# Modulated block: gated depthwise convolution, then squared-ReLU MLP with gated residuals

A Trainium2 kernel in Tile, and a series of changes to it. Each change is traced through the code, then its result is given.

The kernel runs one block over 256 tokens of width 2048: a modulated RMS norm, a gated input projection, a 31-tap depthwise convolution with normalisation, an output projection, and a second modulated norm with a squared-ReLU MLP. Most weights stream in on `nc.sync`, largely in the sequence of the list `order`; `top_up` issues the loads and `take` asserts that each key is used in the sequence of `order`. `split_w` divides each weight given to it into a float32r `hi` part (ScalarE) and a `lo` part (GpSimd or VectorE), six slots each, and TensorE sums the products in PSUM. The convolution is shared among VectorE taps, products made on ScalarE and summed on GpSimd and, for the tiles in `PE_TILES`, matmuls with `diag` tiles over shifted copies in `wide`. Tile tracks the data dependences and slots, while `tc.issue_after` adds order edges on one engine.

## The inputs

The reference program's inputs, by name, type and shape:

~~~text
x: float32 [1, 256, 2048]
c: float32 [1, 2048]
norm1_g: float32 [1, 2048]
norm2_g: float32 [1, 2048]
mod_w: float32 [1, 2048, 12288]
mod_b: float32 [1, 12288]
mlp_w1: float32 [1, 2048, 8192]
mlp_w2: float32 [1, 8192, 2048]
conv_w_in: float32 [1, 2048, 4096]
conv_b_in: float32 [1, 4096]
conv_dw_w: float32 [1, 31, 2048]
conv_dw_b: float32 [1, 2048]
conv_ln_g: float32 [1, 2048]
conv_ln_b: float32 [1, 2048]
conv_w_out: float32 [1, 2048, 2048]
conv_b_out: float32 [1, 2048]
moba_w_qkv: float32 [0, 2048, 6144]
moba_q_g: float32 [0, 128]
moba_k_g: float32 [0, 128]
moba_w_o: float32 [0, 2048, 2048]
fox_w_in: float32 [0, 2048, 8208]
fox_b_f: float32 [0, 16]
fox_q_g: float32 [0, 128]
fox_k_g: float32 [0, 128]
fox_w_o: float32 [0, 2048, 2048]
~~~

## The kernel

This version passes the check below. Parts that the changes do not touch are left out, as marked.

~~~python
from contextlib import ExitStack
from itertools import chain
import concourse.bass as bass
import concourse.tile as tile
from concourse import mybir
from concourse._compat import with_exitstack
F32 = mybir.dt.float32
F32R = mybir.dt.float32r
AF = mybir.ActivationFunctionType
ALU = mybir.AluOpType
PSUM = bass.MemoryType.PSUM
P = 128
T = 256
D = 2048
KT = D // P
FF = 4 * D
QUARTERS = FF // D
TAPS = 31
PAD = TAPS - 1
EPS = 1e-6
VEC = {}
_at = 0
for _name, _n in (
    ("c", KT), ("n1g", KT), ("n2g", KT), ("modb", 6 * KT), ("pick", 4), ("b_in", 2 * KT),
    ("dwb", KT), ("lng", KT), ("lnb", KT), ("b_out", KT), ("dww", KT * TAPS), ("ident", P), ("fold", 2 * P), ("same", 32),
):
    VEC[_name] = _at
    _at += _n
NVEC = _at
SH1, SC1, G1, SH2, SC2, G2 = range(6)
GROUPS = [[4 * w + b for b in range(4)] for w in (G1, SC2)]
ROWS = [nb for g in GROUPS for nb in g]
COLS = [w * KT + k for k in range(KT) for w in (SC1, SH1)]
COLS += [w * KT + k for w in (SH2, G2) for k in range(KT)]
RAW = 5
FIRST = 4
PE_TILES = (0, 1, 2, 10, 12, 14, 15)
POOL_TILE = 9
CONV_AT = {9: (0,), 10: (1,), 11: (2,), 12: (10,), 14: (12,), 15: (14,)}
PAIRS_AT = {9: 4, 10: 4, 11: 4, 12: 4}
ADVANCE = {7: 24, 8: 34, 9: 34, 10: 34, 11: 34, 12: 32, 13: 37, 14: 99}
SHIFT = 2
COPY_AT = {8: 0, 9: 1, 10: 2, 11: 10, 13: 12}
LAST_TAPS = 6
PADDING = 960
UNSHIFTED = 7
LATE_IN = [0] * 8 + [4, 4, 4, 4, 3, 4, 1, 8]
LATE_OUT = [2, 1, 2, 2, 2, 2, 1, 1]
SHIFTS = 2
SCALED_ON_DVE = range(2, 6)
ROOM = 6
COLS_IN = 3
HI_ON_DVE = (2, 5)
COLS_FIRST = 1
ROWS_EARLY = slice(0, 2)
ROWS_IN_HL = slice(2, 6)
URGENT = 400
HELD = 8
EARLY_U = 5
UNSCALED = 2
K_OUTER = [("out", 0), ("up", 0, 1)]
SIDE = 14
ON_DVE = [(("in", HELD, 0), 0), (("out", 0, 1), 1)]
SPLIT_STEPS = range(KT - 4, KT)
SPLIT_LOADS = [("col", w * KT + k) for k in SPLIT_STEPS for w in (SC1, SH1)] + [("first", KT - 1)]
POOLED = [("out", i) for i in range(6)]
IN_PSUM = range(1, 6)
GATES = [(2, 3)] + [(0, 2)] * 6
CHUNKS = 8
AHEAD = 5
NATIVE_AT_FIRST = [("U", 0), ("U", 1), ("B", 0)]
SUM_BY_DMA = ("U", 0)
SLOTS = [(0, name) for name in "PRCAQB"] + [(1, "P"), (0, "U")] + [(1, name) for name in "RCAQBU"]
SUMS = {"R": "C", "Q": "A", "U": "B"}
PLACES = [[(5, (0, 0, 0)), (14, (0, 0, 1)), (21, (0, 1)), (28, (0, 2))]]
PLACES += [[(7, (c - 1, 3)), (14, (c, 0)), (21, (c, 1)), (28, (c, 2))] for c in range(1, CHUNKS - 1)]
PLACES[-1] += [(28, (CHUNKS - 2, 3))]
PLACES += [[(0, (CHUNKS - 1, n)) for n in range(4)]]
@with_exitstack
def conv_block(ctx: ExitStack, tc: tile.TileContext, x, vec, dwq, c_row, mod_r, mod_c, w_first, w_in, w_out, w1, w2, out):
    nc = tc.nc
    const = ctx.enter_context(tc.tile_pool(name="const", bufs=1))
    wts = ctx.enter_context(tc.tile_pool(name="wts", bufs=1))
    acts = ctx.enter_context(tc.tile_pool(name="acts", bufs=1))
    scratch = ctx.enter_context(tc.tile_pool(name="scratch", bufs=1, space=bass.MemoryType.DRAM))
    tmp = ctx.enter_context(tc.tile_pool(name="tmp", bufs=2))
    ps = ctx.enter_context(tc.tile_pool(name="ps", bufs=2, space=PSUM))
    soon = VEC["dww"]
    v = const.tile([P, soon], F32, name="v")
    cond = const.tile([P, KT, P], F32, name="cond")
    nc.scalar.dma_start(cond[0:1], c_row)
    nc.scalar.dma_start(v, vec[:, 0:soon])
    early_scope = tc.tile_pool(name="early", bufs=1)
    early = early_scope.__enter__()
    v2 = early.tile([P, NVEC - soon], F32, name="v2")
    dwq_sb = early.tile([P, 32 * len(PE_TILES)], F32, name="dwq_sb")
    def col(name, j=0, n=1):
        at = VEC[name] + j
        return v[:, at : at + n] if at < soon else v2[:, at - soon : at - soon + n]
    ubufs = [early.tile([P, PAD + T + 1], F32, name=f"u{i}") for i in range(EARLY_U)]
    start_scope = tc.tile_pool(name="start", bufs=1)
    start_pool = start_scope.__enter__()
    xs = start_pool.tile([P, KT, T], F32, name="x0")
    for i in range(2):
        nc.sync.dma_start(xs[:, 8 * i : 8 * i + 8, :], x[:, 8 * i : 8 * i + 8, :])
    both_eps = const.tile([P, 2], F32, name="eps")
    eps, eps4 = both_eps[:, 0:1], both_eps[:, 1:2]
    nc.gpsimd.memset(eps, EPS)
    nc.gpsimd.memset(eps4, 4.0 * EPS)
    ones = const.tile([P, P], F32, name="ones")
    nc.gpsimd.memset(ones, 1.0)
    c_silu = const.tile([P, KT], F32, name="c_silu")
    def clear_ends(ub):
        nc.gpsimd.memset(ub[:, 0:PAD], 0.0)
        nc.gpsimd.memset(ub[:, PAD + T :], 0.0)
    for ub in ubufs:
        clear_ends(ub)
    for i in range(2):
        p = ps.tile([P, 2, 2 * T], F32, name="mm", bufs=2)
# ... lines 120 to 126 left out
    modc = const.tile([P, 6 * KT], F32, name="modc")
# ... lines 128 to 130 left out
    amps = {w: const.tile([P, KT], F32, name=f"amp{w}") for w in (SC1, SC2)}
    warm = const.tile([P, 2], F32, name="warm")
    other = warm[:, 1:2]
    def table(func, after):
        nc.scalar.activation(warm[:, 0:1], after, func)
    table(AF.Abs_reciprocal_sqrt, cond[:, KT - 1, 0:1])
    def urgent():
        return tc.high_priority(offset=URGENT)
    HALF = KT // 2
# ... lines 140 to 144 left out
    order = []
    waiting = {"raw": 0, "first": 0, "vec": 0, "x": 0, "hl": 0, "early": 0}
    room = {"raw": RAW + 1, "first": FIRST + 1, "vec": 1, "x": 0, "hl": 0, "early": 2}
    rows_in_hl = []
    rows_early = []
    todo = []
    def source(key):
        kind = key[0]
        if kind == "mod":
            return mod_r[ROWS.index(key[1]), key[2]]
        if kind == "col":
            return mod_c[COLS.index(key[1])]
        if kind == "first":
            return w_first[key[1]]
        if kind == "in":
            return w_in[key[1] + key[2] * KT]
        if kind == "out":
            return w_out[2 * key[1] + key[2]]
        if kind == "up":
            return w1[key[1], key[2], key[3]]
        if kind == "down":
            return w2[key[1], key[2], key[3]]
        if kind == "x":
            return x
        return vec[:, soon:]
    def home(key):
        return key[0] if key[0] in ("first", "x", "vec") else "hl" if key in rows_in_hl else "early" if key in rows_early else "raw"
    def top_up():
        while todo and waiting[home(todo[0])] < room[home(todo[0])]:
# ... lines 174 to 176 left out
            if tag == "raw":
                raw[key] = wts.tile([P, KT, P], F32, name="raw", bufs=RAW)
            elif tag == "first":
                raw[key] = start_pool.tile([P, 2 * HELD, P], F32, name="first", bufs=FIRST)
            elif tag == "hl":
                raw[key] = [
                    acts.tile([P, 2, 2 * T], F32R, name="hl", bufs=HALF).bitcast(F32).rearrange("p a (k n) -> p (a k) n", n=P)
                    for _ in range(2)
                ]
            elif tag == "early":
                raw[key] = cp.tile([P, KT, P], F32, name="early", bufs=2)
            elif tag == "x":
                raw[key] = x_pool.tile([P, KT, T], F32, name="x1")
            else:
                raw[key] = v2
                with tc.issue_after(state["load"].ins):
                    state["load"] = nc.sync.dma_start(dwq_sb, dwq)
            with tc.issue_after(state["load"].ins) if "load" in state else ExitStack():
                if tag == "hl":
                    first_half = nc.sync.dma_start(raw[key][0], source(key)[:, 0:HALF])
                    with tc.issue_after(first_half.ins):
                        state["load"] = nc.sync.dma_start(raw[key][1], source(key)[:, HALF:])
                elif key in SPLIT_LOADS or key[0] == "down" or key[0] == "up" and key[1:3] not in [(0, n) for n in range(4)]:
                    first_half = nc.sync.dma_start(raw[key][:, 0:HALF], source(key)[:, 0:HALF])
                    with tc.issue_after(first_half.ins):
                        state["load"] = nc.sync.dma_start(raw[key][:, HALF:], source(key)[:, HALF:])
                else:
                    state["load"] = nc.sync.dma_start(raw[key], source(key))
    def take(key):
        assert order[state["used"]] == key, (order[state["used"]], key)
        state["used"] += 1
        waiting[home(key)] -= 1
        top_up()
        return raw.pop(key)
    def split_w(key, engine, only=(0, 1)):
        w = unsplit.pop(key) if key in unsplit else take(key)
        if key == ("up", 0, 0, 0):
            shown[key] = w
        halves = parts.setdefault(key, [])
        for h in only:
            ks = slice(h * HALF, (h + 1) * HALF)
            hi = wts.tile([P, HALF, P], F32R, name="hi", bufs=6)
            lo = wts.tile([P, HALF, P], F32R, name="lo", bufs=6)
            with tc.issue_after(state["silu"]) if key == ("out", 1, 1) else tc.issue_after(state["hi_end"]) if key == ("up", 0, 1, 0) else tc.issue_after(state["guessed"]) if key == ("up", 0, 1, 1) else tc.issue_after(state["act_copied"]) if key == ("out", 1, 0) else tc.issue_after(state["scaled"] if key[2] == 0 else state["hi_end"]) if key[0] == "out" and key[1] > 1 else ExitStack():
                state["w_hi"] = nc.scalar.activation(hi, w[:, ks, :], AF.Copy).ins
            by = nc.vector if (key, h) in ON_DVE else engine
            if key == ("up", 0, 0, 1):
                lows_due.append((lo, w[:, ks, :], hi))
                halves.append((hi, lo))
                continue
            with tc.issue_after(state["e_end"]) if key[0] == "out" and engine is nc.vector else ExitStack():
                end = by.tensor_tensor(lo, w[:, ks, :], hi.bitcast(F32), op=ALU.subtract)
            if by is nc.gpsimd:
                state["pool"] = end.ins
            halves.append((hi, lo))
    def split_act(dst, src, on_act=True):
        if on_act:
            state["hi_end"] = nc.scalar.activation(dst[:, :, 0:T], src, AF.Copy).ins
        else:
            nc.vector.tensor_copy(dst[:, :, 0:T], src)
        state["lo_end"] = nc.vector.tensor_tensor(dst[:, :, T : 2 * T], src, dst[:, :, 0:T].bitcast(F32), op=ALU.subtract).ins
    def mm(p, c, key, acts_of, ks=range(KT), merged=False):
        halves = parts[key]
        for k in ks:
            hi, lo = halves[k // HALF]
            m = acts_of[k // 2][:, k % 2, :]
            if merged:
                out_p, begin, end = p[:, c, 0:T], k == 0, k == KT - 1
                w = hi[:, k % HALF, :]
                nc.tensor.matmul(out_p, w, m[:, 0:T], start=begin, stop=False)
                nc.tensor.matmul(out_p, w, m[:, T : 2 * T], start=False, stop=False)
                state["mm_end"] = nc.tensor.matmul(out_p, lo[:, k % HALF, :], m[:, 0:T], start=False, stop=end)
                continue
            nc.tensor.matmul(p[:, c, :], hi[:, k % HALF, :], m, start=(k == 0), stop=(k == KT - 1))
            state["mm_end"] = nc.tensor.matmul(
                p[:, c, T : 2 * T], lo[:, k % HALF, :], m[:, 0:T], start=False, stop=(k == KT - 1),
                skip_group_check=True,
            )
# ... lines 255 to 276 left out
    def three(p, x_parts, w_parts, begin, end, grouped=True):
        (x_hi, x_lo), (w_hi, w_lo) = x_parts, w_parts
        nc.tensor.matmul(p, x_hi, w_hi, start=begin, stop=False, skip_group_check=not grouped)
        nc.tensor.matmul(p, x_hi, w_lo, start=False, stop=False, skip_group_check=not grouped)
        state["three_end"] = nc.tensor.matmul(p, x_lo, w_hi, start=False, stop=end, skip_group_check=not grouped)
    def turn(k2):
        b = two()
        nc.vector.transpose(b.rearrange("p a t -> p (a t)"), pair_of(xs, k2).rearrange("p c (a j) -> p a c j", j=32))
        nc.sync.dma_start(turned[k2].rearrange("g i f -> (g i) f"), b.rearrange("p a t -> p (a t)"))
    last_on = {}
    def ordered(engine, op):
        with tc.issue_after(last_on[engine]) if engine in last_on else ExitStack():
            last_on[engine] = op().ins
    def on_dve_next(call, *args, **kw):
        ordered("dve", lambda: call(*args, **kw))
    def on_act_next(*args, **kw):
        ordered("act", lambda: nc.scalar.activation(*args, **kw))
    def flip(dst, src):
        on_dve_next(nc.vector.transpose, dst, src)
    def store_blocks(t, b):
        flat = scratch.tile([4, 32, 4, P], F32, name="flat", bufs=4)
        ordered("act", lambda: nc.scalar.dma_start(flat.rearrange("a i g m -> (a i) (g m)"), b))
        return flat
    def load_blocks(w, flat, by):
        engine = nc.scalar if by == "act" else nc.gpsimd
        ordered(by, lambda: engine.dma_start(w.rearrange("p (a m) -> p a m", a=4), flat.rearrange("a i g m -> (i g) a m")))
    def square_relu(w):
        on_act_next(w, w, AF.Relu)
        on_act_next(w, w, AF.Square)
    def views(dst, t, w):
        hi, lo = [dst[:, :, n : n + P].rearrange("p k (a n) -> p k a n", a=4) for n in (t * P, T + t * P)]
        return hi, lo, w.rearrange("p (a k n) -> p k a n", a=4, k=4)
    def u_high(dst, t, w):
        hi, _, src = views(dst, t, w)
        on_act_next(hi, src, AF.Copy)
    def u_low(dst, t, w):
        hi, lo, src = views(dst, t, w)
        on_dve_next(nc.vector.tensor_tensor, lo, src, hi.bitcast(F32), op=ALU.subtract)
    def new_u(chunk):
        if chunk == CHUNKS - 1:
            return mp.tile([P, 4, 2 * T], F32R, name="s", bufs=5)
        return mp.tile([P, 4, 2 * T], F32R, name="u2", bufs=2)
    def flat_two():
        return two().rearrange("p a t -> p (a t)")
    def split(hi, lo, src):
        nc.scalar.activation(hi, src, AF.Copy)
        nc.vector.tensor_tensor(lo, src, hi.bitcast(F32), op=ALU.subtract)
# ... lines 324 to 326 left out
            def block(t, kh):
                return xs[:, HALF * kh + 4 * part : HALF * kh + 4 * part + 4, P * t : P * t + P]
            def keep(name, src):
                split(*[combos[name][:, 4 * part : 4 * part + 4, n : n + P] for n in (0, P)], src)
# ... lines 331 to 339 left out
    PLACE_OF = {"A": (0, 0), "B": (0, 1), "U": (1, 1), "P": (1, 0)}
    def quad_key(chunk, s, name):
        q, h = divmod(chunk, 2)
        return ("up", q, 4 * h + "ABPC".index(name), s)
    def left_of(name, k):
        if name in combos:
            return [combos[name][:, k, n : n + P] for n in (0, P)]
        t, kh = PLACE_OF[name]
        at = HALF * kh + k
        return [hl[at // 2][:, at % 2, n : n + P] for n in (t * P, T + t * P)]
    def whole_of(ev, k):
        _, chunk, name, s, a = ev
        t, kh = PLACE_OF[name]
        return xs[:, HALF * kh + k, t * P : t * P + P]
    def native(ev):
        return ev[0] == "slot" and ev[2:4] in NATIVE_AT_FIRST and ev[1] == 1
    def down_order(chunk):
        return (0, 1) if chunk == 0 else (1, 0)
# ... lines 358 to 383 left out
    def needs_sum(j):
        if j < len(events) and events[j][0] == "slot" and events[j][2] in "RU" and events[j][4] == 0:
            if events[j][1] > 1 and events[j][2:4] == SUM_BY_DMA:
                return []
            return [quad_key(events[j][1], events[j][3], SUMS[events[j][2]])]
        return []
    held_raw = {}
    def raw_of(key):
        if key not in held_raw:
            held_raw[key] = take(key)
        return held_raw[key]
    def script():
        seen = set()
        def fresh(keys):
            keys = [k for k in keys if k not in seen]
            seen.update(keys)
            return keys
# ... lines 401 to 438 left out
    def prepare(j):
        prepare_high(j)
        prepare_low(j)
    prepared = {}
    def prepare_high(j):
# ... lines 444 to 446 left out
        with urgent():
# ... lines 448 to 450 left out
            if not whole:
                hi = wts.tile([P, HALF, P], F32R, name="hi", bufs=6)
                lo = wts.tile([P, HALF, P], F32R, name="lo", bufs=6)
# ... lines 454 to 469 left out
    def fetch():
        tile_of = mp.tile([P, 4, 512], F32, name="s", bufs=5)
# ... lines 472 to 480 left out
    def mlp():
        tt = nc.vector.tensor_tensor
        whole = ps.tile([P, 2, 2 * T], F32, name="mm", bufs=2)
        spare = ps.tile([P, 2, 2 * T], F32, name="mm", bufs=2)
        accs = [ps_two().rearrange("p a t -> p (a t)") for _ in range(2)]
        banks = {"A": whole[:, 0, :], "R": whole[:, 1, :], "P": accs[0], "U": accs[0], "Q": accs[1]}
        banks["B"], banks["C"] = [ps.tile([P, 512], F32, name=name, bufs=1) for name in ("small", "row")]
# ... lines 488 to 490 left out
        def at_tick(j, *fns):
            tasks.setdefault(j, []).extend(fns)
# ... lines 493 to 500 left out
        def y_at(n, t, cs):
            return y[:, 512 * (2 * n + t) + cs.start : 512 * (2 * n + t) + cs.stop]
        def preload(job):
            for t, cs, p in sums_of(job):
                on_act_next(p, y_at(job[1], t, cs), AF.Copy)
        def dve(*args, **kw):
            return lambda: on_dve_next(tt, *args, **kw)
        def turn(j, ticks, dst, t, b, w, by="act"):
            stored, loaded, relu, high, low = ticks
            at_tick(j + stored, lambda: flats.append(store_blocks(t, b)))
# ... lines 511 to 514 left out
        def u_of(chunk, g):
            def tile_of():
                if u2[chunk][g] is None:
                    u2[chunk][g] = new_u(chunk)
                return u2[chunk][g]
            return tile_of
        def after_slot(j, chunk, name):
            def late(usual, at_end):
                return [usual if chunk < CHUNKS - 1 else at_end]
# ... lines 524 to 590 left out
        def spread_gates(row, begin, end):
            flipped = x_pool.tile([P, 32], F32, name="flipped")
            on_dve_next(nc.vector.transpose, flipped, modc[:, 4 * KT : 6 * KT])
            n = (end - begin) // 2
            gates = scratch.tile([1, 2 * n * P], F32, name=f"gates{begin}")
# ... lines 596 to 601 left out
        def finish_y(n, t, cs, p):
            s = y_at(n, t, cs)
            at_d = slice(512 * n + cs.start, 512 * n + cs.stop)
            on_dve_next(tt, s, p, gate_row[:, at_d], op=ALU.mult)
            on_dve_next(tt, s, s, residual[n, t][:, cs], op=ALU.add)
            nc.sync.dma_start(out[:, t, at_d], s)
# ... lines 608 to 610 left out
        for j, ev in enumerate(events):
# ... lines 612 to 623 left out
            if ev == ("slot", CHUNKS - 1, "A", 1, 1):
                gate_row = mp.tile([P, D], F32, name="s", bufs=5)
# ... lines 626 to 636 left out
    def mod_chunk(nb, kg):
# ... lines 638 to 641 left out
        if begin:
            mod_finish()
            row_ps.append(ps.tile([P, 512], F32, name="row", bufs=1))
# ... lines 645 to 650 left out
        if end:
            r = tmp.tile([P, 512], F32, name="rowsb", bufs=1)
# ... lines 653 to 655 left out
    def shift_row(w):
        row_ps.append(ps.tile([P, 512], F32, name="row", bufs=1))
        for k in range(KT):
            g = k % 4
            nc.tensor.matmul(
                row_ps[0][32 * g : 32 * g + 32, 0:P], shz[:, k, :], w[:, k, :], start=(k < 4), stop=(k >= KT - 4),
            )
    def fold_shift():
        r = tmp.tile([P, 512], F32, name="rowsb", bufs=1)
        p = ps.tile([P, 512], F32, name="row", bufs=1)
# ... lines 666 to 679 left out
    def mod_finish():
        while pending:
            ats, nj, r = pending.pop(0)
            n = len(ats)
            p = ps.tile([P, 512], F32, name="row", bufs=1)
# ... lines 685 to 692 left out
    def mod_col_halves(at):
# ... lines 694 to 696 left out
        for h in range(2):
            ks = slice(h * HALF, (h + 1) * HALF)
            in_order(lambda: nc.vector.scalar_tensor_tensor(
                w[:, ks, :], w[:, ks, :], 1.0, cond[:, ks, :], op0=ALU.mult, op1=ALU.mult, accum_out=accs[h]
            ))
        in_order(lambda: nc.vector.scalar_tensor_tensor(
            accs[0], accs[0], other, col("modb", at), op0=ALU.add, op1=ALU.add
        ))
        if which in amps:
            in_order(lambda: nc.vector.tensor_tensor(amps[which][:, k : k + 1], accs[0], col("n1g", k), op=ALU.mult))
    def mod_col(at):
        w = take(("col", at)).rearrange("p k n -> p (k n)")
        which, k = divmod(at, KT)
        acc = modc[:, at : at + 1]
        if which == SH2 and "cond" in state:
            n = HALF * P
            for half, total in zip(state["cond"], (acc, rest2[:, k : k + 1])):
                nc.vector.scalar_tensor_tensor(w[:, 0:n], w[:, 0:n], 1.0, half, op0=ALU.mult, op1=ALU.mult, accum_out=total)
                w = w[:, n:]
            return
        with tc.issue_after(state["e_end"]) if "e_end" in state else ExitStack():
            nc.vector.scalar_tensor_tensor(w, w, 1.0, cb, op0=ALU.mult, op1=ALU.mult, accum_out=acc)
        if which in amps:
            return nc.vector.scalar_tensor_tensor(
                amps[which][:, k : k + 1], acc, col("modb", at), col("n1g", k), op0=ALU.add, op1=ALU.mult
            )
        elif which != SH2:
            return mod_bias(at, 1, acc)
    def mods(keys):
        for key in keys:
            if key[0] == "mod":
                mod_chunk(*key[1:])
            else:
                mod_col(key[1])
    def mcol(which, k):
        return modc[:, which * KT + k : which * KT + k + 1]
    def column_sum(p, tiles, first=True, last=True):
        for i, s in enumerate(tiles):
            nc.tensor.matmul(
                p, ones, s, start=first and i == 0, stop=last and i == len(tiles) - 1
            )
    def inverse_root(ms, src, scale, r, then=None):
        w = two()
        guess, q = w[:, 0, :], w[:, 1, :]
# ... lines 741 to 755 left out
    def rms_factor(total, ms, r, times=1):
        return inverse_root(ms, total, 1.0 / (times * D), r)
    def ps_two():
        return ps.tile([P, 2, T], F32, name="acc", bufs=2)
    def two():
        return tmp.tile([P, 2, T], F32, name="two", bufs=6)
    def pair_of(tiles, k2):
        if tiles is xs:
            return xs[:, 2 * k2 : 2 * k2 + 2, :]
        return tiles[k2 // 2][:, 2 * (k2 % 2) : 2 * (k2 % 2) + 2, :]
    def spread(r):
        return r[:, None, :].to_broadcast([P, 2, T])
    hl = [None] * HALF
    def new_hl(k2):
        hl[k2] = acts.tile([P, 2, 2 * T], F32R, name="hl", bufs=HALF)
        return hl[k2]
    def scaled(k2, r):
        n = two()
        nc.vector.tensor_tensor(n, pair_of(xs, k2), spread(r), op=ALU.mult)
        return n
# ... lines 776 to 783 left out
    def squares(src, s=None):
        s = cp.tile([P, 4, T], F32, name="sq", bufs=1) if s is None else s
        state["sq"] = nc.scalar.activation(s, src, AF.Square).ins
        return s
# ... lines 788 to 791 left out
    def by_tokens(job):
        return job[0] == "up" and job[2] > 1
    quota = {("in", i): n for i, n in enumerate(LATE_IN)}
    quota.update({("out", i): LATE_OUT[i] for i in range(HALF)})
    after = {}
    for job in jobs:
        n = quota.get(job, 0)
        after[job], late = late[:n], late[n:]
        if job == ("in", KT - 1):
            rows_in_hl += after[job][ROWS_IN_HL]
            rows_early += after[job][ROWS_EARLY]
            after[job] = cols_in + after[job]
    assert not late
    def by_col(k):
        return [("col", SC1 * KT + k), ("col", SH1 * KT + k)]
    def held_w(*ks):
        return [("first", k) for k in ks]
    for k in range(KT):
        order += by_col(k) + held_w(k)
    order += [jobs[HELD] + (0,), ("vec", 0), jobs[HELD] + (1,)]
    parts_early = [("out", 1, 0)]
    for n, job in enumerate(jobs):
# ... lines 814 to 824 left out
    def splits(job):
        for c in range(2):
            if job + (c,) in parts_early:
                continue
            on_pool = job[0] == "in" or job in POOLED
            with urgent():
                split_w(job + (c,), nc.gpsimd if on_pool else nc.vector)
    def evac(p, cs=slice(0, 2), out=None):
        t1 = two()[:, cs, :]
        t2 = two()[:, cs, :] if out is None else out
        nc.scalar.activation(t1, p[:, cs, T : 2 * T], AF.Copy)
        nc.vector.tensor_tensor(t2, p[:, cs, 0:T], t1, op=ALU.add)
        return t2
# ... lines 838 to 841 left out
    p = ps.tile([P, 512], F32, name="small", bufs=1)
# ... lines 843 to 852 left out
    with urgent():
        part = two()[:, 0, :]
        nc.scalar.activation(part, p[:, 0:T], AF.Copy)
        p = ps.tile([P, 512], F32, name="row", bufs=1)
        nc.tensor.matmul(p[:, 0:T], ones, part, start=True, stop=True)
        r1 = start_pool.tile([P, T], F32, name="r")
        rms_factor(p[:, 0:T], p[:, T : 2 * T], r1, 32)
    def pair(p):
        return p.rearrange("p (c t) -> p c t", c=2)
    held = []
    for _ in range(2):
        p = ps.tile([P, 2, 2 * T], F32, name="mm", bufs=2)
        held += [pair(p[:, n, :]) for n in range(2)]
    held += [ps.tile([P, 2, T], F32, name="acc", bufs=2) for _ in range(2)]
    held += [pair(ps.tile([P, 512], F32, name=name, bufs=1)) for name in ("small", "row")]
    def in_order(op):
        with tc.issue_after(state["dve"].ins) if "dve" in state else ExitStack():
            state["dve"] = op()
# ... lines 871 to 880 left out
    def take_col(at):
        if ("col", at) in SPLIT_LOADS:
            mod_col_halves(at)
        else:
            in_order(lambda: mod_col(at))
    def act_low(k):
        c = k % 2
        dst, src = hl[k // 2][:, c, :], scaled_out[k]
        in_order(lambda: nc.vector.tensor_tensor(dst[:, T : 2 * T], src, dst[:, 0:T].bitcast(F32), op=ALU.subtract))
    def scaled_pair(k2):
        n = two()
        in_order(lambda: nc.vector.tensor_tensor(n, pair_of(xs, k2), spread(r1), op=ALU.mult))
        return n
# ... lines 894 to 918 left out
    conv_pool = tc.tile_pool(name="conv", bufs=1)
    cp = conv_pool.__enter__()
    cv_pool = tc.tile_pool(name="cvs", bufs=1, side="right")
    cvp = cv_pool.__enter__()
    cvs = [cvp.tile([P, 4, T], F32, name=f"cv{i}") for i in range(4)]
    cz = cvp.tile([P, KT, 35], F32, name="cz")
    nc.gpsimd.memset(cz, 0.0)
    nc.gpsimd.tensor_copy(cz[:, :, 3], c_silu)
    def cv(k):
        return cvs[k // 4][:, k % 4, :]
    u = {}
    ubufs += [cp.tile([P, PAD + T + 1], F32, name=f"u{i}") for i in range(EARLY_U, 9)]
    for ub in ubufs[EARLY_U:]:
        clear_ends(ub)
    def tap_of(ct, j):
        return u[ct][:, j : j + T], col("dww", ct * TAPS + j)
    def tap(out, acc, ct, j):
        s, w = tap_of(ct, j)
        if j == 0:
# ... lines 938 to 942 left out
        else:
            nc.vector.scalar_tensor_tensor(out, s, w, acc, op0=ALU.mult, op1=ALU.add)
    def join(out, acc, s):
        nc.vector.tensor_tensor(out, acc, s, op=ALU.add)
    def conv_steps(ct):
        acc = ps.tile([P, 2, T], F32, name="acc", bufs=2)
        rest = cp.tile([P, T], F32, name="rest", bufs=2)
# ... lines 950 to 970 left out
    def advance(n):
        for _ in range(n):
            next(conv_taps, None)
    pair_sums = []
    def pool_pairs(n):
        ct = POOL_TILE
        if not pair_sums:
            pair_sums.append([cp.tile([P, 2, T], F32, name="pairs", bufs=1), 0])
        total, done = pair_sums[0]
        for at in range(done, done + n, 2):
            products = cp.tile([P, 4, T], F32, name="sq", bufs=1)
# ... lines 982 to 997 left out
    def find_shift():
        state["small"] = ps.tile([P, 512], F32, name="small", bufs=1)
        p = state["small"][:, 0:T]
        column_sum(p, [cv(k) for k in range(SHIFT)])
        state["shift"] = cp.tile([P, T], F32, name="shift", bufs=1)
        for dst in (state["small"][:, T : 2 * T], state["shift"]):
            nc.scalar.activation(dst, p, AF.Copy, scale=-1.0 / (SHIFT * P))
    def add_shift(tiles, n):
        by = state["small"][:, None, T : 2 * T].to_broadcast([P, n, T])
        nc.vector.tensor_tensor(tiles, tiles, by, op=ALU.add)
# ... lines 1008 to 1014 left out
    def stats(b):
        s = squares(cvs[b])
        for k in range(2):
            sum_round([(cv(4 * b + 2 * m + k), s[:, 2 * m + k, :]) for m in range(2)], b == 0 and k == 0)
    def fold_stats(sums):
        st = ps.tile([P, 2, 2 * T], F32, name="mm", bufs=2)
        for n in range(2):
            nc.tensor.matmul(st[:, n, 0:T], col("fold", n * P, P), sums, start=True, stop=False)
        return st
    def add_stats(st, pairs, last):
        for n, (d, q) in enumerate(pairs):
            stop = last and n == len(pairs) - 1
            nc.tensor.matmul(st[:, 0, 0:T], ones, d, start=False, stop=stop)
            state["sum_end"] = nc.tensor.matmul(st[:, 1, 0:T], ones, q, start=False, stop=stop)
    wides = {}
    def copy_wide(ct, on_act=(0, 1), on_dve=()):
        if ct not in wides:
            wides[ct] = cp.tile([P, 4, T + 28], F32, name="wide", bufs=2)
        for q in range(4):
            for g in range(4):
                part = 1 if g % 2 or (q, g) == (3, 2) else 0
                dst = wides[ct][32 * q : 32 * q + 32, g, :]
                src = u[ct][32 * g : 32 * g + 32, q : q + T + 28]
                if part in on_dve:
                    state["copied"] = nc.vector.tensor_copy(dst, src).ins
                elif part in on_act:
                    state["act_copied"] = nc.scalar.activation(dst, src, AF.Copy).ins
    diags = {}
    def make_diag(ct):
        diags[ct] = cp.tile([P, 32, 32], F32, name="diag", bufs=2)
        at = PE_TILES.index(ct)
        with tc.issue_after(state["pool"]):
            nc.gpsimd.tensor_tensor(
                diags[ct],
                col("same", 0, 32)[:, None, :].to_broadcast([P, 32, 32]),
                dwq_sb[:, 32 * at : 32 * at + 32][:, :, None].to_broadcast([P, 32, 32]),
                op=ALU.mult,
            )
    def pe_conv(ct, sq=None, between=None):
        wide = wides.pop(ct)
        diag = diags.pop(ct)
        p = ps.tile([P, 2, 2 * T], F32, name="mm", bufs=2)[:, 0, 0:T] if sq is None else ps_two()[:, 0, :]
        if sq is not None:
            nc.tensor.matmul(p, col("ident", 0, P), state["shift"], start=True, stop=False)
        for m in range(8):
            if between is not None and m == LAST_TAPS:
                between()
            for g in range(4):
                with tc.issue_after(state["stats_end"].ins) if between is not None else ExitStack():
                    state["conv_end"] = nc.tensor.matmul(
                        p[32 * g : 32 * g + 32, :], diag[:, 8 * g + m, :], wide[:, g, 4 * m : 4 * m + T],
                        start=(m == 0 and sq is None), stop=(m == 7),
                    )
        with urgent():
            if ct == 14:
                state["cv14"] = nc.vector.scalar_tensor_tensor(
                    cv(ct), p, col("dwb", ct), state["shift"], op0=ALU.add, op1=ALU.add
                ).ins
            elif sq is None:
                nc.scalar.activation(cv(ct), p, AF.Identity, bias=col("dwb", ct))
            else:
                state["cv15"] = nc.vector.tensor_scalar(cv(ct), p, col("dwb", ct), None, op0=ALU.add).ins
                nc.scalar.activation(sq, p, AF.Square, bias=col("dwb", ct))
    def gate(i, t2):
        sg = two()[:, 0, :]
        state["sg"] = nc.scalar.activation(sg, t2[:, 1, :], AF.Sigmoid, bias=col("b_in", KT + i))
        u[i] = ubufs[i % len(ubufs)]
        nc.vector.scalar_tensor_tensor(
            u[i][:, PAD : PAD + T], t2[:, 0, :], col("b_in", i), sg, op0=ALU.add, op1=ALU.mult
        )
        return sg
    def mix(ct):
        pe_conv(ct)
        if ct == SHIFT - 1:
            find_shift()
    with urgent():
        split_w(jobs[HELD] + (0,), nc.gpsimd)
        take(("vec", 0))
        with tc.issue_after(state["w_hi"]):
            gate(0, held[0])
        for i in range(1, 6):
            gate(i, held[i])
        with tc.issue_after(state["sg"].ins):
            split_w(jobs[HELD] + (1,), nc.gpsimd)
        with tc.issue_after(state["w_hi"]):
            gate(6, held[6])
        gate(7, held[7])
    advance(ADVANCE[HELD - 1])
    nc.vector.tensor_scalar(col("lng", 0, KT), col("lng", 0, KT), -4.0, None, op0=ALU.mult)
    for n, job in enumerate(jobs):
        if n < HELD:
            continue
        for ct in CONV_AT.get(n, ()) + ((15,) if n == KT - 1 else ()):
            make_diag(ct)
        if n < len(jobs) - 1:
            splits(jobs[n + 1])
        else:
            for j in range(AHEAD):
                prepare(j)
        if n in COPY_AT:
            with tc.issue_after(state["sg"].ins) if n == HELD else ExitStack():
                copy_wide(COPY_AT[n])
        if n == KT - 1:
            for key in parts_early:
# ... lines 1119 to 1122 left out
        elif not by_tokens(job):
            p = ps.tile([P, 2, 2 * T], F32, name="mm", bufs=2)
        if by_tokens(job) and i == 2:
            sums = ps.tile([P, 2, 2 * T], F32, name="mm", bufs=2)
# ... lines 1127 to 1142 left out
        elif kind == "in":
            rows = list(after[job]) if i < KT - 1 else []
            if i == KT - 1:
                state["e_end"] = state["copied"]
                mods(cols_in[:COLS_FIRST])
            for c in range(2) if i < KT - 1 else (1, 0):
                for ks in (range(HALF), range(HALF, KT)):
                    mm(p, c, job + (c,), hl, ks, i == KT - 1)
                    with tc.issue_after(state["mm_end"].ins):
                        mods(rows[:1])
                    del rows[:1]
            if i == KT - 1:
                room["hl"] = len(rows_in_hl)
                top_up()
        elif by_tokens(job):
# ... lines 1158 to 1163 left out
        if kind == "in":
# ... lines 1165 to 1193 left out
            sq = cp.tile([P, 4, T], F32, name="sq", bufs=1)
# ... lines 1195 to 1198 left out
            def last_sums():
                with urgent(), tc.issue_after(state["conv_end"].ins):
                    sum_round([(cv(k), sq[:, k - 12, :]) for k in (12, 13)], last=(1,))
                    sum_round([(cv(14), sq[:, 2, :])], last=(0,))
                with urgent():
                    state["sums"] = nc.scalar.activation(sums, state["small"][:, 0:T], AF.Copy).ins
# ... lines 1205 to 1222 left out
            x_pool = ctx.enter_context(tc.tile_pool(name="res", bufs=1))
            room["x"] = 1
            shc = x_pool.tile([P, 2 * UNSCALED], F32, name="shc")
            gb = x_pool.tile([P, KT], F32, name="gb")
            rest2 = x_pool.tile([P, KT], F32, name="rest2")
# ... lines 1228 to 1231 left out
            with urgent():
                mu = cvp.tile([P, T], F32, name="mu")
                mu2 = cvp.tile([P, T], F32, name="mu2")
                factor = ps.tile([P, 512], F32, name="small", bufs=1)
# ... lines 1236 to 1262 left out
            sqacc = acts.tile([P, T], F32, name="sqacc")
            pad = ctx.enter_context(tc.tile_pool(name="pad", bufs=1, side="right"))
            whole_pad = pad.tile([P, PADDING], F32, name="pad")
            mp = ctx.enter_context(tc.tile_pool(name="mlp", bufs=1, side="right"))
# ... lines 1267 to 1270 left out
            turned = scratch.tile([HALF, 4, 32, 2 * T], F32, name="turned")
            highs, lows = [], []
            shw = x_pool.tile([P, 2], F32, name="shw")
            continue
        if kind == "out":
# ... lines 1276 to 1306 left out
            if at % ROOM == 0:
                highs.append(mp.tile([P, min(ROOM, KT - at), SHIFTS + T], F32R, name="s", bufs=5))
            if at % HALF == 0:
                lows.append(mp.tile([P, HALF, T], F32R, name=("s", "u2")[len(lows)], bufs=(5, 2)[len(lows)]))
# ... lines 1311 to 1323 left out
            if i == IN_PSUM[0]:
                state["cond"] = []
                for h in range(2):
                    half = ps.tile([P, 2, 2 * T], F32, name="mm", bufs=2).rearrange("p a b -> p (a b)")
# ... lines 1328 to 1336 left out
            if i == HALF - 1:
              with urgent():
# ... lines 1339 to 1349 left out
                sp = ps.tile([P, 512], F32, name="small", bufs=1)
# ... lines 1351 to 1353 left out
        elif kind == "up":
# ... lines 1355 to 1380 left out
            if i == 1:
                room_two = [flat_two() for _ in range(6)] + [tmp.tile([P, 512], F32, name="rowsb", bufs=1)]
                combos = {name: mp.tile([P, HALF, 2 * P], F32R, name="s", bufs=5) for name in "RCQ"}
                e_tiles += [mp.tile([P, KT, P], F32, name="s", bufs=5) for _ in range(2)]
# ... lines 1385 to 1390 left out
def kernel(x, c, norm1_g, norm2_g, mod_w, mod_b, mlp_w1, mlp_w2, conv_w_in, conv_b_in, conv_dw_w,
           conv_dw_b, conv_ln_g, conv_ln_b, conv_w_out, conv_b_out, **unused):
    import numpy as np
    import concourse.bacc as bacc
    from concourse.bass_utils import run_bass_kernel_spmd
    def cols(a):
        return np.asarray(a).reshape(-1, P).T
    def blocks(w):
        kk, n = w.shape
        return np.ascontiguousarray(w.reshape(kk // D, KT, P, n // P, P).transpose(3, 0, 2, 1, 4))
    dww = np.asarray(conv_dw_w)[0].reshape(TAPS, KT, P).transpose(2, 1, 0).reshape(P, KT * TAPS)
    taps = np.zeros((32, D), np.float32)
    taps[:TAPS] = np.asarray(conv_dw_w)[0]
    dwq = taps.reshape(8, 4, KT, 4, 32).transpose(1, 4, 2, 3, 0).reshape(P, KT, 32)[:, list(PE_TILES)]
    dwq = np.ascontiguousarray(dwq.reshape(P, 32 * len(PE_TILES)))
    pick = np.tile(np.eye(32, 4, dtype=np.float32), (4, 1))
    fold = np.zeros((P, 2 * P), np.float32)
    fold[: P // 2, :P] = fold[P // 2 :, P:] = 1.0 / 32
    m = np.asarray(mod_w)[0]
    mod_r = m.reshape(4, 4, P, 24, 512).transpose(3, 0, 2, 1, 4)[ROWS]
    mod_c = m.T.reshape(6 * KT, P, D)[COLS]
    w_in = blocks(np.asarray(conv_w_in)[0])[:, 0]
    tiles = [n + c * KT for n in range(HELD) for c in range(2)]
    w_first = np.ascontiguousarray(w_in[tiles].transpose(2, 1, 0, 3))
    w2 = np.asarray(mlp_w2)[0].reshape(QUARTERS, 2, 2, 4, P, 4, 512).copy()
    turned_rows = w2.reshape(QUARTERS, 2, 2, 4, 4, 32, 4, 512).transpose(0, 1, 2, 4, 5, 3, 6, 7).reshape(w2.shape)
    turned_rows[0, 0, 0] = w2[0, 0, 0]
    w2 = turned_rows.transpose(0, 5, 1, 2, 4, 3, 6)
    w2 = w2.reshape(w2.shape[:-1] + (2, 2, 4, 32)).swapaxes(-3, -2)
    w2 = np.ascontiguousarray(w2.reshape(QUARTERS, KT // 2, 2, P, KT, P))
    w1_tiles = blocks(np.asarray(mlp_w1)[0])[0 : KT // 4, 0]
    w1 = np.asarray(mlp_w1)[0].reshape(2, 2, 4, P, QUARTERS, 4, 512).transpose(4, 5, 0, 1, 3, 2, 6)
    w1 = np.ascontiguousarray(w1.reshape(QUARTERS, KT // 2, 2, P, KT, P))
    w1[0, 0:2] = w1_tiles.reshape(2, 2, P, KT, P)
    arrays = {
        "x": np.ascontiguousarray(np.asarray(x)[0].T.reshape(KT, P, T).transpose(1, 0, 2)),
        "vec": np.ascontiguousarray(np.concatenate(
            [cols(c), cols(norm1_g), cols(norm2_g), cols(mod_b), pick, cols(conv_b_in), cols(conv_dw_b),
             cols(conv_ln_g), cols(conv_ln_b), cols(conv_b_out), dww, np.eye(P, dtype=np.float32), fold, np.tile(np.eye(32, dtype=np.float32), (4, 1))], axis=1)),
        "dwq": dwq,
        "c_row": np.ascontiguousarray(np.asarray(c).reshape(1, KT, P)),
        "mod_r": np.ascontiguousarray(mod_r.reshape(len(ROWS), 4, P, KT, P)),
        "mod_c": np.ascontiguousarray(mod_c.reshape(len(COLS), P, KT, P)),
        "w_first": w_first,
        "w_in": w_in,
        "w_out": blocks(np.asarray(conv_w_out)[0])[:, 0],
        "w1": w1,
        "w2": w2,
    }
    nc = bacc.Bacc("TRN2", target_bir_lowering=False, num_devices=1, dynamic_dma_scratch_size=2048)
    aps = [nc.dram_tensor(n, a.shape, F32, kind="ExternalInput").ap() for n, a in arrays.items()]
    out = nc.dram_tensor("out", (P, 2, D), F32, kind="ExternalOutput").ap()
# ... lines 1443 to 1449 left out
~~~

## The check

Each version is built for the chip and then run in the instruction-level simulator with its race detector on. The run must end, and the outputs must be finite and agree with the reference within bounds. A version can fail by a data race (a PSUM bank conflict among them), a semaphore race, a deadlock, NaN or inf, wrong values, a read of memory that it has not written, or a refusal by the build. The simulator fills memory that was never written with NaN and refuses most reads of bytes that still belong to an earlier tile. Tile gives a tile its slot at its first write; tiles of one tag take their slots in the order in which the code first writes them, while other ready work may be reordered; a deadlock over slots is found when the kernel is built.

## Change 1, to the kernel above

This one passes the check and is taken as given; some later changes start from it.

~~~diff
--- before.py
+++ after.py
@@ -28,10 +28,13 @@
     _at += _n
 NVEC = _at
 SH1, SC1, G1, SH2, SC2, G2 = range(6)
-GROUPS = [[4 * w + b for b in range(4)] for w in (G1, SC2)]
+GROUPS = [[4 * w + b for b in range(n)] for w, n in ((G1, 4), (SC2, 3))]
 ROWS = [nb for g in GROUPS for nb in g]
 COLS = [w * KT + k for k in range(KT) for w in (SC1, SH1)]
 COLS += [w * KT + k for w in (SH2, G2) for k in range(KT)]
+COLS_BETWEEN = {8: (0, SC2 * KT + 12), 9: (3, SC2 * KT + 13), 10: (1, SC2 * KT + 14), 13: (0, SC2 * KT + 15)}
+COLS += [at for _, at in COLS_BETWEEN.values()]
+POOL_COLS = (SC2 * KT + 13, SC2 * KT + 14)
 RAW = 5
 FIRST = 4
 PE_TILES = (0, 1, 2, 10, 12, 14, 15)
@@ -44,7 +47,7 @@
 LAST_TAPS = 6
 PADDING = 960
 UNSHIFTED = 7
-LATE_IN = [0] * 8 + [4, 4, 4, 4, 3, 4, 1, 8]
+LATE_IN = [0] * 8 + [3, 3, 3, 4, 3, 3, 1, 8]
 LATE_OUT = [2, 1, 2, 2, 2, 2, 1, 1]
 SHIFTS = 2
 SCALED_ON_DVE = range(2, 6)
@@ -708,6 +711,15 @@
         w = take(("col", at)).rearrange("p k n -> p (k n)")
         which, k = divmod(at, KT)
         acc = modc[:, at : at + 1]
+        if which == SC2:
+            if at in POOL_COLS:
+                with tc.issue_after(state["pool"]):
+                    nc.gpsimd.tensor_tensor(w, w, cb, op=ALU.mult)
+                nc.scalar.activation(w, w, AF.Copy, accum_out=acc)
+            else:
+                nc.vector.scalar_tensor_tensor(w, w, 1.0, cb, op0=ALU.mult, op1=ALU.mult, accum_out=acc)
+            nc.scalar.activation(acc, acc, AF.Identity, bias=col("modb", at))
+            return nc.scalar.activation(amps[which][:, k : k + 1], acc, AF.Copy, scale=col("n2g", k))
         if which == SH2 and "cond" in state:
             n = HALF * P
             for half, total in zip(state["cond"], (acc, rest2[:, k : k + 1])):
@@ -797,6 +809,9 @@
     for job in jobs:
         n = quota.get(job, 0)
         after[job], late = late[:n], late[n:]
+        if job[0] == "in" and job[1] in COLS_BETWEEN:
+            place, at = COLS_BETWEEN[job[1]]
+            after[job].insert(place, ("col", at))
         if job == ("in", KT - 1):
             rows_in_hl += after[job][ROWS_IN_HL]
             rows_early += after[job][ROWS_EARLY]
~~~

## Change 2, on top of change 1

~~~diff
--- before.py
+++ after.py
@@ -22,7 +22,7 @@
 _at = 0
 for _name, _n in (
     ("c", KT), ("n1g", KT), ("n2g", KT), ("modb", 6 * KT), ("pick", 4), ("b_in", 2 * KT),
-    ("dwb", KT), ("lng", KT), ("lnb", KT), ("b_out", KT), ("dww", KT * TAPS), ("ident", P), ("fold", 2 * P), ("same", 32),
+    ("dwb", KT), ("lng", KT), ("lnb", KT), ("b_out", KT), ("dww", KT * TAPS), ("ident", P), ("fold", 2 * P),
 ):
     VEC[_name] = _at
     _at += _n
@@ -80,7 +80,7 @@
 PLACES[-1] += [(28, (CHUNKS - 2, 3))]
 PLACES += [[(0, (CHUNKS - 1, n)) for n in range(4)]]
 @with_exitstack
-def conv_block(ctx: ExitStack, tc: tile.TileContext, x, vec, dwq, c_row, mod_r, mod_c, w_first, w_in, w_out, w1, w2, out):
+def conv_block(ctx: ExitStack, tc: tile.TileContext, x, vec, dwd, c_row, mod_r, mod_c, w_first, w_in, w_out, w1, w2, out):
     nc = tc.nc
     const = ctx.enter_context(tc.tile_pool(name="const", bufs=1))
     wts = ctx.enter_context(tc.tile_pool(name="wts", bufs=1))
@@ -96,7 +96,6 @@
     early_scope = tc.tile_pool(name="early", bufs=1)
     early = early_scope.__enter__()
     v2 = early.tile([P, NVEC - soon], F32, name="v2")
-    dwq_sb = early.tile([P, 32 * len(PE_TILES)], F32, name="dwq_sb")
     def col(name, j=0, n=1):
         at = VEC[name] + j
         return v[:, at : at + n] if at < soon else v2[:, at - soon : at - soon + n]
@@ -192,8 +191,6 @@
                 raw[key] = x_pool.tile([P, KT, T], F32, name="x1")
             else:
                 raw[key] = v2
-                with tc.issue_after(state["load"].ins):
-                    state["load"] = nc.sync.dma_start(dwq_sb, dwq)
             with tc.issue_after(state["load"].ins) if "load" in state else ExitStack():
                 if tag == "hl":
                     first_half = nc.sync.dma_start(raw[key][0], source(key)[:, 0:HALF])
@@ -223,6 +220,10 @@
             with tc.issue_after(state["silu"]) if key == ("out", 1, 1) else tc.issue_after(state["hi_end"]) if key == ("up", 0, 1, 0) else tc.issue_after(state["guessed"]) if key == ("up", 0, 1, 1) else tc.issue_after(state["act_copied"]) if key == ("out", 1, 0) else tc.issue_after(state["scaled"] if key[2] == 0 else state["hi_end"]) if key[0] == "out" and key[1] > 1 else ExitStack():
                 state["w_hi"] = nc.scalar.activation(hi, w[:, ks, :], AF.Copy).ins
             by = nc.vector if (key, h) in ON_DVE else engine
+            if key == ("out", 0, 1) and by is nc.vector:
+                state["low_due"] = (lo, w[:, ks, :], hi)
+                halves.append((hi, lo))
+                continue
             if key == ("up", 0, 0, 1):
                 lows_due.append((lo, w[:, ks, :], hi))
                 halves.append((hi, lo))
@@ -727,7 +728,7 @@
                 w = w[:, n:]
             return
         with tc.issue_after(state["e_end"]) if "e_end" in state else ExitStack():
-            nc.vector.scalar_tensor_tensor(w, w, 1.0, cb, op0=ALU.mult, op1=ALU.mult, accum_out=acc)
+            state["col_end"] = nc.vector.scalar_tensor_tensor(w, w, 1.0, cb, op0=ALU.mult, op1=ALU.mult, accum_out=acc).ins
         if which in amps:
             return nc.vector.scalar_tensor_tensor(
                 amps[which][:, k : k + 1], acc, col("modb", at), col("n1g", k), op0=ALU.add, op1=ALU.mult
@@ -1051,20 +1052,13 @@
                 dst = wides[ct][32 * q : 32 * q + 32, g, :]
                 src = u[ct][32 * g : 32 * g + 32, q : q + T + 28]
                 if part in on_dve:
-                    state["copied"] = nc.vector.tensor_copy(dst, src).ins
+                    state["copied"] = state["dve_copied"] = nc.vector.tensor_copy(dst, src).ins
                 elif part in on_act:
                     state["act_copied"] = nc.scalar.activation(dst, src, AF.Copy).ins
     diags = {}
     def make_diag(ct):
         diags[ct] = cp.tile([P, 32, 32], F32, name="diag", bufs=2)
-        at = PE_TILES.index(ct)
-        with tc.issue_after(state["pool"]):
-            nc.gpsimd.tensor_tensor(
-                diags[ct],
-                col("same", 0, 32)[:, None, :].to_broadcast([P, 32, 32]),
-                dwq_sb[:, 32 * at : 32 * at + 32][:, :, None].to_broadcast([P, 32, 32]),
-                op=ALU.mult,
-            )
+        nc.sync.dma_start(diags[ct], dwd[PE_TILES.index(ct)])
     def pe_conv(ct, sq=None, between=None):
         wide = wides.pop(ct)
         diag = diags.pop(ct)
@@ -1082,9 +1076,10 @@
                     )
         with urgent():
             if ct == 14:
-                state["cv14"] = nc.vector.scalar_tensor_tensor(
-                    cv(ct), p, col("dwb", ct), state["shift"], op0=ALU.add, op1=ALU.add
-                ).ins
+                with tc.issue_after(state["dve_copied"]):
+                    state["cv14"] = nc.vector.scalar_tensor_tensor(
+                        cv(ct), p, col("dwb", ct), state["shift"], op0=ALU.add, op1=ALU.add
+                    ).ins
             elif sq is None:
                 nc.scalar.activation(cv(ct), p, AF.Identity, bias=col("dwb", ct))
             else:
@@ -1160,6 +1155,9 @@
             if i == KT - 1:
                 state["e_end"] = state["copied"]
                 mods(cols_in[:COLS_FIRST])
+                lo, w, hi = state.pop("low_due")
+                with urgent(), tc.issue_after(state["col_end"]):
+                    state["late_low"] = nc.vector.tensor_tensor(lo, w, hi.bitcast(F32), op=ALU.subtract).ins
             for c in range(2) if i < KT - 1 else (1, 0):
                 for ks in (range(HALF), range(HALF, KT)):
                     mm(p, c, job + (c,), hl, ks, i == KT - 1)
@@ -1417,7 +1415,9 @@
     taps = np.zeros((32, D), np.float32)
     taps[:TAPS] = np.asarray(conv_dw_w)[0]
     dwq = taps.reshape(8, 4, KT, 4, 32).transpose(1, 4, 2, 3, 0).reshape(P, KT, 32)[:, list(PE_TILES)]
-    dwq = np.ascontiguousarray(dwq.reshape(P, 32 * len(PE_TILES)))
+    dwd = np.zeros((len(PE_TILES), P, 32, 32), np.float32)
+    for p in range(P):
+        dwd[:, p, :, p % 32] = dwq[p]
     pick = np.tile(np.eye(32, 4, dtype=np.float32), (4, 1))
     fold = np.zeros((P, 2 * P), np.float32)
     fold[: P // 2, :P] = fold[P // 2 :, P:] = 1.0 / 32
@@ -1441,8 +1441,8 @@
         "x": np.ascontiguousarray(np.asarray(x)[0].T.reshape(KT, P, T).transpose(1, 0, 2)),
         "vec": np.ascontiguousarray(np.concatenate(
             [cols(c), cols(norm1_g), cols(norm2_g), cols(mod_b), pick, cols(conv_b_in), cols(conv_dw_b),
-             cols(conv_ln_g), cols(conv_ln_b), cols(conv_b_out), dww, np.eye(P, dtype=np.float32), fold, np.tile(np.eye(32, dtype=np.float32), (4, 1))], axis=1)),
-        "dwq": dwq,
+             cols(conv_ln_g), cols(conv_ln_b), cols(conv_b_out), dww, np.eye(P, dtype=np.float32), fold], axis=1)),
+        "dwd": dwd,
         "c_row": np.ascontiguousarray(np.asarray(c).reshape(1, KT, P)),
         "mod_r": np.ascontiguousarray(mod_r.reshape(len(ROWS), 4, P, KT, P)),
         "mod_c": np.ascontiguousarray(mod_c.reshape(len(COLS), P, KT, P)),
~~~

The change loads each diag tile ready-made from dwd instead of building it on GpSimd, and moves the last low-part subtraction of ("out", 0, 1) later. Two things are to be checked: whether the late first write of that lo gets one of six slots without a circular wait, and whether a make_diag DMA waiting for a diag slot holds back no nc.sync load its release needs.

The `lo` tiles have `bufs=6`. At `n == KT - 1`, job 15 owns four: two values of `c` times two halves. `("out", 0)` adds four, one of them in `low_due`, and `parts_early` names one key, `("out", 1, 0)`, with two halves. The out tiles first written up to and including the late one number at most 3 + 2 + 1 = 6. Job 15's four are read by its own `mm` calls, which use `hl` and parts split earlier and no out tile. Their release therefore needs nothing from the late write, and six slots suffice.

`diag` has `bufs=2`. A slot is freed by the matmuls of `pe_conv`, which read `diag`, `wide` and no `raw` tile. The DMA in `make_diag` has no `issue_after` and does not set `state["load"]`, so the chain of loads is not tied to it. `wide` copies `u[ct]`, so a release also needs the weights of job `ct`. The two DMAs at `n == KT - 1` wait for the matmuls of tiles 10 and 12, whose weights `splits` took at `n == 9` and `n == 11`; the earlier DMAs wait for tiles 0, 1 and 2, whose weights came before the loop. Those loads stand ahead of the DMAs in the code, so no load behind a DMA is needed for its slot. The contents match: `dwd[:, p, :, p % 32] = dwq[p]` stores the product that `same` and `dwq_sb` gave.

Verdict: it passes the check.

Result: the version passed the check.

## Change 3, on top of change 2

~~~diff
--- before.py
+++ after.py
@@ -1089,9 +1089,10 @@
         sg = two()[:, 0, :]
         state["sg"] = nc.scalar.activation(sg, t2[:, 1, :], AF.Sigmoid, bias=col("b_in", KT + i))
         u[i] = ubufs[i % len(ubufs)]
-        nc.vector.scalar_tensor_tensor(
-            u[i][:, PAD : PAD + T], t2[:, 0, :], col("b_in", i), sg, op0=ALU.add, op1=ALU.mult
-        )
+        with tc.issue_after(state["late_low"]) if i == KT - 1 else ExitStack():
+            nc.vector.scalar_tensor_tensor(
+                u[i][:, PAD : PAD + T], t2[:, 0, :], col("b_in", i), sg, op0=ALU.add, op1=ALU.mult
+            )
         return sg
     def mix(ct):
         pe_conv(ct)
@@ -1122,7 +1123,7 @@
             for j in range(AHEAD):
                 prepare(j)
         if n in COPY_AT:
-            with tc.issue_after(state["sg"].ins) if n == HELD else ExitStack():
+            with tc.issue_after(state["w_hi"]) if n == HELD else ExitStack():
                 copy_wide(COPY_AT[n])
         if n == KT - 1:
             for key in parts_early:
~~~

The change orders the u write of the last gate behind state["late_low"], and the copy_wide call at n == HELD behind state["w_hi"] instead of the sigmoid. Two things are to be checked: whether late_low, with its wait for a lo slot, depends on nothing that follows gate(15), and whether the hi slot behind that w_hi is released without needing copy_wide(0).

`late_low` is the VectorE subtraction that first writes the second `lo` half of `("out", 0, 1)`. It reads a raw tile and a `hi` tile whose writers stand earlier in the code. Out tiles of tag `lo` up to this write are three of `("out", 0)`, at most two of `("out", 1, 0)` and this one: six, equal to `bufs=6`. At worst all earlier `lo` tiles must leave, job 15's four last, and its `mm` calls release them from `hl` and their own parts, without `u[15]`. The gate consumes those products, so the new edge runs forward only.

At `n == HELD`, `splits(jobs[n + 1])` has just run, so `w_hi` is the second half of `("in", 9, 1)`. Four `hi` tiles of job 8 and four of job 9 meet six slots, so two must be released. Job 8's `mm` calls with `c = 0` read its first half for `range(HALF)` and its second for `range(HALF, KT)`. They need `hl`, job 8's parts and a PSUM `mm` tile freed by the first gates. None reads `wides[0]`, and all copies of `copy_wide(0)` are on ScalarE, where the edge applies.

Verdict: it passes the check.

Result: the version passed the check.

## Change 4, on top of change 1

~~~diff
--- before.py
+++ after.py
@@ -809,9 +809,6 @@
     for job in jobs:
         n = quota.get(job, 0)
         after[job], late = late[:n], late[n:]
-        if job[0] == "in" and job[1] in COLS_BETWEEN:
-            place, at = COLS_BETWEEN[job[1]]
-            after[job].insert(place, ("col", at))
         if job == ("in", KT - 1):
             rows_in_hl += after[job][ROWS_IN_HL]
             rows_early += after[job][ROWS_EARLY]
~~~

The change removes the lines that insert the four SC2 columns of COLS_BETWEEN into the after lists, leaving their definitions, the shortened GROUPS and the mod_col branch. Two things are to be checked: whether amps[SC2][:, 12:16] is written by some path before it is read, and whether order and the mods calls still list the same keys in the same sequence for take.

`GROUPS` gives SC2 three blocks: 16, 17 and 18. A block is 512 columns, four tiles of `P`, so the row path covers k = 0 to 11. Tiles 12 to 15 belong to block 19, which `ROWS.index(key[1])` cannot find. The other writer is the `if which == SC2:` branch of `mod_col`, for columns 76 to 79. Their keys reached `mods` through `after[job].insert(place, ("col", at))`, which is gone. `LATE_IN` sums to 28, seven blocks times four loads, `LATE_OUT` to 13, which is `KT - COLS_IN`; `assert not late` leaves no room for four more.

The remaining entries of each `after` list keep their sequence, since `late[:n]` is untouched, so `take` is not where this breaks.

`amps[SC2]` is a `const` tile that keeps columns 12 to 15 unwritten. Scaling the second norm's 16 tiles reads them and meets uninitialised memory. `modc[:, 76:80]` loses this writer too, but `nc.gpsimd.memset(modc, 0.0)` still writes it before its reader, the transpose in `spread_gates`.

Verdict: it reads memory that it has not written, or goes out of bounds.

Result: the version read memory that it had not written, or went out of bounds.

~~~text
RuntimeError: Attempt to read data for sbuf tensor amp4_124 (id: 21) accessed memory that's uninitialized
~~~
